# Modulated transformer block: Fourier mixing, MLP and forget-gate attention

A Trainium2 kernel in raw Bass, and a series of changes to it. Each change is traced through the code, then its result is given.

The kernel computes six modulation vectors from `c_in` and applies them around Fourier mixing and an MLP, then runs attention, for 256 rows of width 2048. The sync engine streams weight tiles into the four slots of `raw`. For a modulation tile the vector engine accumulates into a half of `scr`, and the tensor engine then sums that half over partitions with `ones`; for a matmul weight the scalar and vector engines split the tile into a high and a low part, and `half` issues three matmuls per product. Each engine runs its own program and orders itself by semaphores: `raw_loaded` and `raw_used` for tiles, `mod_read` and `mod_cols` for the modulation sums, `n_posed`, `n_scaled` and `n_low` for the transposed activations. `Tally` keeps the expected counts, inside hardware loops as well.

## The inputs

The reference program's inputs, by name, type and shape:

~~~text
x: float32 [1, 256, 2048]
c: float32 [1, 2048]
ctx: float32 [1, 256, 2048]
c_ctx: float32 [2048]
w_mod: float32 [1, 2048, 12288]
b_mod: float32 [1, 12288]
norm_g: float32 [1, 4, 2048]
w_mlp_in: float32 [1, 2048, 8192]
w_mlp_out: float32 [1, 8192, 2048]
fnet_w_out: float32 [1, 2048, 2048]
hgrn_w_in: float32 [0, 2048, 10240]
hgrn_lb: float32 [1, 2, 2048]
hgrn_gnorm: float32 [0, 128]
hgrn_w_out: float32 [0, 2048, 2048]
diff_w_qkv: float32 [0, 2048, 6144]
diff_lambda: float32 [0, 4, 128]
diff_subln: float32 [0, 256]
diff_w_out: float32 [0, 2048, 2048]
g_attn_2: float32 [1, 2048]
w_in_2: float32 [1, 2048, 6152]
b_f_2: float32 [1, 8]
g_out_sb_2: float32 [1, 1024]
g_out_fox_2: float32 [1, 1024]
w_out_2: float32 [1, 2048, 2048]
g_mlp_2: float32 [1, 2048]
w_up_2: float32 [1, 2048, 8192]
w_down_2: float32 [1, 8192, 2048]
g_final_2: float32 [2048]
~~~

## The kernel

This version passes the check below. Parts that the changes do not touch are left out, as marked.

~~~python
from collections import defaultdict
from contextlib import ExitStack, contextmanager
import numpy as np
import concourse.bass as bass
from concourse import mybir
P = 128
SEQ = 256
D = 2048
TT = SEQ // P
KT = D // P
CW = 512
NC = D // CW
HALVES = KT // 2
LEAD = 4
RAW = 4
QUARTERS = 4
HD = 128
HEADS = 8
GH = 4
GROUPS = 4
EPS = 1e-6
GROUP_DIM = 256
FG = D // GROUP_DIM
MASKED = -1e30
C_ID, C_GE, C_LE, C_ONE, C_SB, C_FOX = 0, 128, 256, 384, 512, 896
C_ALL = 1280
V_C, V_G0, V_G2, V_GA, V_GM, V_GO = (KT * i for i in range(6))
V_ALL = 6 * KT
GATE_AHEAD = 15
FNET_AFTER = range(2, 14)
SEQ_AHEAD = 5
SHIFT_AT = GATE_AHEAD + len(FNET_AFTER) - KT
MOD_AFTER = (2, 5, 8, 11, 14, 18, 22, 26)
MOD_LOOPS = KT // len(MOD_AFTER)
TURN_BANKS = (0, 1, 4, 5, 6, 7, 2, 3)
SLOTS = {5: (("z", 0),), 7: (("z", 1), ("mid", 0)), 10: (("z", 2), ("mid", 1), ("out", 0)),
         13: (("z", 3), ("mid", 2), ("out", 1)), 15: (("mid", 3), ("out", 2)), 18: (("out", 3),),
         21: (("turn", 0),), 23: (("turn", 1),)}
LAST_SLOTS = {0: (("z", 0),), 2: (("z", 1), ("mid", 0)), 4: (("z", 2), ("mid", 1), ("out", 0)),
              6: (("z", 3), ("mid", 2), ("out", 1)), 8: (("mid", 3), ("out", 2)), 9: (("out", 3),),
              11: (("turn", 0), ("turn", 1))}
OUT_ORDER = [(0, 0), (0, 1), (0, 2), (1, 0), (1, 1), (1, 2), (0, 3), (1, 3)] + \
            [(c, j) for c in (2, 3) for j in range(4)]
class Tally:
    def __init__(self):
        self.c = defaultdict(int)
        self.q, self.start, self.per = None, 0, {}
    def at(self, name, d=0):
        v = self.c[name] + d
        per = self.per.get(name, 0)
        return v if self.q is None or per == 0 else self.q * per + (v - self.start * per)
    def add(self, name, k=1):
        self.c[name] += k
    def arrived(self):
        v = 16 * (self.c["raw"] // RAW + 1)
        per = 16 * (self.per.get("raw", 0) // RAW)
        return v if self.q is None or per == 0 else self.q * per + (v - self.start * per)
    @contextmanager
    def loop(self, eng, start, stop, **per):
        before = dict(self.c)
        with eng.Fori(start, stop) as q:
            self.q, self.start, self.per = q, start, per
            yield q
        self.q, self.start, self.per = None, 0, {}
        for name in set(self.c) | set(per):
            one = self.c[name] - before.get(name, 0)
            assert one == per.get(name, 0), (name, one)
            self.c[name] = before.get(name, 0) + one * (stop - start)
def in_column(g, r):
    kind, part = divmod(g, 2)
    return kind * 3 * HEADS * HD + r * HEADS * HD + part * CW
def program(nc, x, c_in, w_mod, b_mod, norm_g, w_mlp_in, w_mlp_out, fnet_w, g_attn, w_in, b_f,
# ... lines 73 to 75 left out
    ACT = mybir.ActivationFunctionType
    ALU = mybir.AluOpType
    AX = mybir.AxisListType
    ctx = ExitStack()
    with ctx:
        def sb(name, shape, dtype=f32):
            return ctx.enter_context(nc.sbuf_tensor(name, shape, dtype))
        def sem(name):
            return ctx.enter_context(nc.semaphore(name))
# ... lines 85 to 92 left out
        grow = sb("grow", [P, D])
        scr = sb("scr", [P, 2 * D])
        extra = sb("extra", [P, 1536])
        junk = sb("junk", [P, CW])
        probs = sb("probs", [P, 2, 384])
        fin = sb("fin", [P, CW])
        cst = sb("cst", [P, C_ALL])
        cols = sb("cols", [P, V_ALL])
        silu_t = sb("silu_t", [P, 2 * KT])
        silu_c = sb("silu_c", [P, KT])
        mcol = sb("mcol", [P, 4 * KT])
        scale1 = sb("scale1", [P, KT])
        scale2 = sb("scale2", [P, KT])
        shift1 = sb("shift1", [P, KT])
        ssq = sb("ssq", [P, TT * NC])
        ms = sb("ms", [P, TT])
        sd = sb("sd", [P, TT])
        rstd = sb("rstd", [P, TT])
        wf = sb("wf", [P, KT * HEADS])
        wf_high = sb("wf_high", [P, KT * HEADS], f32r)
        wf_low = sb("wf_low", [P, KT * HEADS], f32r)
        bf = sb("bf", [P, TT * HEADS])
        fl = sb("fl", [P, TT * HEADS])
        fe = sb("fe", [P, TT * HEADS])
        csum = sb("csum", [P, TT * HEADS])
        negmax = sb("negmax", [P, TT * GH])
        psums = sb("psums", [P, TT * GH])
        precip = sb("precip", [P, TT * GH])
# ... lines 121 to 123 left out
        ps = ctx.enter_context(nc.psum_tensor("ps", [P, 8, CW], f32))
        def lin(n):
            return ps[:, 2 * (n % 2):2 * (n % 2) + 2, :]
        def side(b):
            return ps[:, 4 + b, :]
        ident = cst[:, C_ID:C_ID + P]
        ones = cst[:, C_ONE:C_ONE + P]
        h_high, h_low = h_both[:, :, 0, :], h_both[:, :, 1, :]
        def mod_acc(v):
            return scr[:, 0:D] if v in (1, 3) else scr[:, D:2 * D]
        def seq_dft(g):
            g %= SEQ_AHEAD
            if g < 2:
                return grow[:, g * D // 2:(g + 1) * D // 2].rearrange("p (d n) -> p d n", d=2)
            return acc[:, :, (g - 2) * CW:(g - 1) * CW]
        relu = scr[:, 0:TT * CW].rearrange("p (t n) -> p t n", t=TT)
        hidden = scr[:, TT * CW:2 * TT * CW].rearrange("p (t n) -> p t n", t=TT)
        tables = extra[:, :].rearrange("p (t n) -> p t n", t=2)
        turned = extra[:, 0:2 * CW].rearrange("p (b n) -> p b n", b=2)
        qT = acc[:, 0, :].rearrange("p (b h s) -> p b h s", b=2, h=GH)
        kT = acc[:, 1, :].rearrange("p (b h s) -> p b h s", b=2, h=GH)
        vv = grow[:, :].rearrange("p (b t n) -> p b t n", b=2, t=TT)
        stage = scr[:, 0:TT * CW].rearrange("p (t n) -> p t n", t=TT)
        heads = scr[:, TT * CW:2 * TT * CW].rearrange("p (t n) -> p t n", t=TT)
        normed = scr[:, 2 * TT * CW:3 * TT * CW].rearrange("p (t n) -> p t n", t=TT)
        sel = scr[0:HEADS, 3 * TT * CW:4 * TT * CW].rearrange("p (h n) -> p h n", h=HEADS)
        zs = extra[:, 0:768].rearrange("p (b n) -> p b n", b=2)
        ew = extra[:, 768:1536].rearrange("p (b n) -> p b n", b=2)
        negc = sb("negc", [HEADS, SEQ])
        raw_loaded = [sem(f"raw_loaded{i}") for i in range(RAW)]
        raw_used = sem("raw_used")
        high_ready = sem("high_ready")
        low_first = sem("low_first")
        half_used = sem("half_used")
        x_in, cst_in, dft_in, vec_in = sem("x_in"), sem("cst_in"), sem("dft_in"), sem("vec_in")
        grow_in, gate_in, sel_in = sem("grow_in"), sem("gate_in"), sem("sel_in")
        vec_turned, vec_ready = sem("vec_turned"), sem("vec_ready")
        act_link, vec_link, pool_link = sem("act_link"), sem("vec_link"), sem("pool_link")
        silu_exp, silu_ready = sem("silu_exp"), sem("silu_ready")
        acc_init = [sem(f"acc_init{v}") for v in range(6)]
        mod_read = sem("mod_read")
        mod_cols = sem("mod_cols")
        part_summed, part_read, part_cols = sem("part_summed"), sem("part_read"), sem("part_cols")
        squared = sem("squared")
        ms_ready, sd_ready, rstd_ready = sem("ms_ready"), sem("sd_ready"), sem("rstd_ready")
        yn_ready = sem("yn_ready")
        seq_done, seq_taken = sem("seq_done"), sem("seq_taken")
        scaled, dft_done = sem("scaled"), sem("dft_done")
        dft_high, dft_low = sem("dft_high"), sem("dft_low")
        acc_zero = sem("acc_zero")
        summed = sem("summed")
        up_taken, up_ready = sem("up_taken"), sem("up_ready")
# ... lines 176 to 197 left out
        def _(eng):
            t = Tally()
            def load(src, shape=None):
                slot = t.c["raw"] % RAW
                if t.c["raw"] >= RAW or t.q is not None:
                    eng.wait_ge(raw_used, t.at("raw", 1 - RAW))
                dst = raw[:, slot, :]
                if shape is not None:
                    dst = dst.rearrange("p (k n) -> p k n", k=4)
                eng.dma_start(dst, src).then_inc(raw_loaded[slot], 16)
                t.add("raw")
            def chunk(w, row, col):
                load(w[bass.ds(row, 4 * P), bass.ds(col, CW)].rearrange("(k p) n -> p k n", p=P), 4)
            def mod_tile(unit, kk):
                load(w_mod[bass.ds(kk * P, P), unit * D:(unit + 1) * D])
            eng.wait_ge(vec_in, 16 * 8)
# ... lines 214 to 231 left out
            def mlp_chunk(w1, w2, q, ch):
                step, j = divmod(ch, 4)
                if step < NC:
                    chunk(w1, j * 4 * P, q * D + step * CW)
                else:
                    chunk(w2, q * D + j * 4 * P, (step - NC) * CW)
# ... lines 238 to 271 left out
            for part in range(2):
                piece = slice(part * D // 2, (part + 1) * D // 2)
                for tt, ready in ((1, final_second), (0, final_first)):
                    eng.wait_ge(ready, part + 1)
                    eng.dma_start(outv[:, tt, piece], acc[:, tt, piece]).then_inc(out_done, 16)
            eng.wait_ge(out_done, 16 * 4)
        @block.gpsimd
        def _(eng):
            for v in range(6):
                if v >= 2:
                    eng.wait_ge(mod_read, v if v == 5 else v - 1)
                eng.memset(mod_acc(v), 0.0).then_inc(pool_link, 1)
                eng.wait_ge(pool_link, v + 1)
                eng.dma_start(mod_acc(v)[0:1, :], b_mod[0:1, v * D:(v + 1) * D]).then_inc(acc_init[v], 16)
                if v == 3:
                    eng.wait_ge(dft_done, FG)
# ... lines 288 to 296 left out
            eng.memset(acc[:, :, :], 0.0).then_inc(acc_zero, 1)
            eng.wait_ge(mod_read, 6)
            eng.wait_ge(n_posed, 2 * TT * NC)
            eng.dma_start(sel, select).then_inc(sel_in, 16)
# ... lines 301 to 303 left out
        def _(eng):
            t = Tally()
            def half(n, hh, high, low):
# ... lines 307 to 310 left out
                else:
                    t.add("raw")
                    eng.wait_ge(raw_used, t.at("raw", 0))
                for tt in range(TT):
                    for kk in range(2):
                        k = 2 * hh + kk
                        wh = w_high[:, slot, kk * CW:(kk + 1) * CW]
                        wl = w_low[:, slot, kk * CW:(kk + 1) * CW]
                        ah = high[:, k, tt * P:(tt + 1) * P]
                        al = low[:, k, tt * P:(tt + 1) * P]
                        dst = lin(n)[:, tt, :]
                        eng.matmul(dst, ah, wh, start=(k == 0), stop=False)
                        eng.matmul(dst, ah, wl, start=False, stop=False)
                        last = eng.matmul(dst, al, wh, start=False, stop=(k == KT - 1))
                last.then_inc(half_used, 1)
                t.add("half")
            def sum_partitions_to_columns(v, place):
                if place:
                    eng.wait_ge(mod_cols, t.c["mod_cols"])
                for j in range(KT):
                    last = eng.matmul(ps[:, 3, place * KT + j:place * KT + j + 1],
                                      mod_acc(v)[:, j * P:(j + 1) * P], ones[:, 0:1], start=True, stop=True)
                last.then_inc(mod_read, 1)
                t.add("mod_cols")
            def sum_scale_2_by_quarters():
                for part in range(4):
                    if part < 3:
                        eng.wait_ge(part_summed, part + 1)
                    else:
                        eng.wait_ge(raw_used, t.c["raw"])
                    for j in range(4 * part, 4 * part + 4):
                        last = eng.matmul(ps[:, TURN_BANKS[4 + part], j:j + 1],
                                          mod_acc(4)[:, j * P:(j + 1) * P], ones[:, 0:1], start=True, stop=True)
                    last.then_inc(part_read if part < 3 else mod_read, 1)
                t.add("mod_cols")
            def sum_partitions_to_rows(v):
                for j in range(NC):
                    last = eng.matmul(side(j), ones, mod_acc(v)[:, j * CW:(j + 1) * CW], start=True, stop=True)
                last.then_inc(mod_read, 1)
                t.add("mod_cols")
            def turn(dst, src):
                for b in range(4):
                    last = eng.transpose(dst[:, b * P:(b + 1) * P], src[:, b * P:(b + 1) * P], ident)
                return last
            def norm_turn(first, stop):
                for i in range(first, stop):
                    j, tt = divmod(i, TT)
                    t.add("norm")
                    eng.wait_ge(xn_ready, t.c["norm"])
                    turn(ps[:, TURN_BANKS[i], :], acc[:, tt, j * CW:(j + 1) * CW]).then_inc(n_posed, 1)
            def h_ready(hh):
                if hh % 2 == 0:
                    eng.wait_ge(n_low, t.c["norm"] - 6 + hh)
            def turn_hidden(tt, mods_read):
# ... lines 365 to 368 left out
                elif mods_read:
                    eng.wait_ge(mod_cols, mods_read)
                turn(side(0), hidden[:, tt, :]).then_inc(t_posed, 1)
                t.add("t")
            def mlp(start, stop, mods=(), mods_read=0):
                def step(n, c, high, low, first):
                    for hh in range(HALVES):
                        first(hh)
                        half(n, hh, high, low)
                        if t.c["half"] % 2 == 0 and (4 * n + hh // 2) - 2 in mods:
                            t.add("raw")
                        if 1 <= n <= NC and hh in (1, 3):
                            turn_hidden(hh // 2, mods_read)
                with t.loop(eng, start, stop, half=64, chunk=32, raw=32 + len(mods), summed=NC, up=NC, t=2 * NC):
                    for c in range(NC):
                        if c < 2:
                            eng.wait_ge(summed, t.at("summed", c - 1))
                        else:
                            eng.wait_ge(up_taken, t.at("up", -1))
                        step(c, c, h_high, h_low, h_ready if c == 0 else lambda hh: None)
                        t.add("up")
                    for c in range(NC):
                        if c < 2:
                            eng.wait_ge(up_taken, t.at("up", c - 1))
                        else:
                            eng.wait_ge(summed, t.at("summed", -1))
                        def hidden_ready(hh):
                            if c == 0 and hh % 2 == 0:
                                eng.wait_ge(t_low, t.at("t", hh + 2 - 2 * NC) if hh < 6 else t.at("t", 0))
                        step(NC + c, c, u_high, u_low, hidden_ready)
                        t.add("summed")
# ... lines 400 to 405 left out
            def over_sequence(g):
                for d in range(2):
                    k = 2 * g + d
                    for tt in range(TT):
                        last = eng.matmul(side(2 * (g % 2) + d), acc[:, tt, k * P:(k + 1) * P],
                                          tables[:, tt, 0:2 * SEQ], start=(tt == 0), stop=(tt == 1))
                last.then_inc(seq_done, 1)
# ... lines 413 to 416 left out
            for v in range(2):
                t.add("raw", KT)
                eng.wait_ge(raw_used, t.c["raw"])
                sum_partitions_to_columns(v, v)
            for g in range(FG):
# ... lines 422 to 434 left out
            eng.wait_ge(dft_low, FG)
            t.add("raw", GATE_AHEAD)
            for c in range(NC):
                if c >= 2:
# ... lines 439 to 442 left out
                    if hh % 2 and ch in FNET_AFTER:
                        t.add("raw")
                    if hh % 2 and ch == 10:
                        sum_partitions_to_rows(2)
                t.add("summed")
            t.add("raw", KT - SHIFT_AT)
            eng.wait_ge(raw_used, t.c["raw"])
            eng.wait_ge(summed, NC)
            sum_partitions_to_columns(3, 2)
            norm_turn(0, 4)
            eng.wait_ge(mod_cols, 4)
            t.add("raw", KT)
            sum_scale_2_by_quarters()
            for i in range(4, 8):
                if i < 7:
                    eng.wait_ge(part_cols, i - 3)
                else:
                    eng.wait_ge(mod_cols, 5)
                norm_turn(i, i + 1)
            mlp(0, MOD_LOOPS, MOD_AFTER)
            sum_partitions_to_rows(5)
            mlp(MOD_LOOPS, QUARTERS, mods_read=6)
            norm_turn(0, 8)
            def forget_logits():
                eng.wait_ge(f_low, 1)
                for k in range(KT):
                    piece = slice(k * HEADS, (k + 1) * HEADS)
                    both = h_both[:, k, :, :].rearrange("p e s -> p (e s)")
                    eng.matmul(side(2)[0:HEADS, :], wf_high[:, piece], both, start=(k == 0), stop=False)
# ... lines 472 to 474 left out
            def forget_turn():
                eng.wait_ge(f_rows, 1)
                for tt in range(TT):
                    last = eng.transpose(side(3)[:, tt * HEADS:(tt + 1) * HEADS], negc[:, tt * P:(tt + 1) * P],
                                         cst[0:HEADS, C_ID:C_ID + HEADS])
                last.then_inc(f_turned, 1)
            def forget_sums():
# ... lines 482 to 488 left out
                eng.matmul(col[:, HEADS:2 * HEADS], one, lf[0], start=True, stop=False)
                eng.matmul(col[:, HEADS:2 * HEADS], le, lf[1], start=False, stop=True).then_inc(c_sum, 1)
            def scores(g, i):
                n = t.c["z"]
# ... lines 493 to 545 left out
            def turn_mixed(g, tt):
# ... lines 547 to 549 left out
                else:
                    eng.wait_ge(m_scaled, 2 * g + 1)
                turn(side(0), normed[:, tt, :]).then_inc(m_posed, 1)
            def attention(g, jobs):
                for job, i in jobs:
                    {"z": scores, "mid": middle, "out": weigh_values, "turn": turn_mixed}[job](g, i)
            def turn_qk(n, tt):
# ... lines 557 to 562 left out
                if r == 0 and tt == 0 and g >= 2:
                    eng.wait_ge(m_scaled, 2 * (g - 1))
                turn(side(0), stage[:, tt, :]).then_inc(a_posed, 1)
            for n in range(3 * GROUPS):
                if n < 2:
# ... lines 568 to 601 left out
        def _(eng):
            t = Tally()
            def link(ins):
                ins.then_inc(act_link, 1)
                t.add("link")
                eng.wait_ge(act_link, t.at("link", 0))
            def high_part():
                h = t.c["high"]
                slot = t.c["raw"] % RAW
                if h % 2 == 0:
                    eng.wait_ge(raw_loaded[slot], t.arrived())
                if h >= LEAD or t.q is not None:
                    eng.wait_ge(half_used, t.at("high", 1 - LEAD))
                eng.activation(w_high[:, h % LEAD, :], raw[:, slot, (h % 2) * 2 * CW:(h % 2 + 1) * 2 * CW],
                               ACT.Copy).then_inc(high_ready, 1)
                t.add("high")
                if h % 2:
                    t.add("raw")
            def square_sum(src, column):
                if t.c["squared"] or t.q is not None:
                    eng.wait_ge(squared, t.at("squared", 0))
                t.add("squared")
                eng.activation(junk[:, :], src, ACT.Square, accum_out=ssq[:, column:column + 1])\
                   .then_inc(squared, 1)
            def step_squares(target, c, done):
                eng.wait_ge(summed, done)
                for tt in range(TT):
                    square_sum(target[:, tt, c * CW:(c + 1) * CW], tt * NC + c)
            def root():
                t.add("root")
                eng.wait_ge(ms_ready, t.c["root"])
                eng.activation(sd[:, :], ms[:, :], ACT.Sqrt).then_inc(sd_ready, 1)
            def scale_turned(i, scale, shift):
                j = i // TT
                t.add("norm")
                eng.wait_ge(n_posed, t.c["norm"])
                if t.c["norm"] > 2:
                    eng.wait_ge(n_low, t.c["norm"] - 2)
                for b in range(4):
                    k = 4 * j + b
                    src, dst = ps[:, TURN_BANKS[i], b * P:(b + 1) * P], turned[:, i % 2, b * P:(b + 1) * P]
                    if shift is None:
                        last = eng.activation(dst, src, ACT.Copy, scale=scale[:, k:k + 1])
                    else:
                        last = eng.activation(dst, src, ACT.Identity, scale=scale[:, k:k + 1],
                                              bias=shift[:, k:k + 1])
                last.then_inc(n_scaled, 1)
            def residual_squares():
                for i in range(TT * NC):
                    tt, j = divmod(i, NC)
                    t.add("x_updated")
                    eng.wait_ge(x_updated, t.c["x_updated"])
                    square_sum(xs[:, tt, j * CW:(j + 1) * CW], i)
            def mlp_body(target, mods=(), ahead=True):
                for y in range(64):
                    if y < 60 or ahead:
# ... lines 658 to 688 left out
            eng.wait_ge(vec_ready, 1)
            eng.activation(silu_t[:, 0:KT], cols[:, V_C:V_C + KT], ACT.Exp, scale=-1.0).then_inc(silu_exp, 1)
            eng.wait_ge(x_in, 16)
            for i in range(TT * NC):
# ... lines 693 to 704 left out
            eng.wait_ge(seq_taken, SEQ_AHEAD)
            eng.wait_ge(mod_cols, 2)
            def scale_and_shift(g):
                if g >= SEQ_AHEAD:
# ... lines 709 to 722 left out
            for g in range(FG):
# ... lines 724 to 726 left out
                eng.activation(h_high[:, 2 * g:2 * g + 2, :],
                               lin(g)[:, 0, :].rearrange("p (e s) -> p e s", e=2), ACT.Copy).then_inc(dft_high, 1)
            t.add("raw", 2 * KT + GATE_AHEAD)
            def fnet_high():
                high_part()
                if t.c["high"] % 2 == 0 and t.c["high"] // 2 - 1 in FNET_AFTER:
                    t.add("raw")
# ... lines 734 to 737 left out
                    fnet_high()
                if y % HALVES == 7:
                    t.add("done", 8)
                    t.add("summed")
                    step_squares(acc, y // HALVES, t.c["summed"])
            t.add("raw", KT - SHIFT_AT + KT)
            root()
            residual_squares()
            root()
            eng.wait_ge(mod_cols, 4)
            for i in range(TT * NC):
                if i % 2 == 0:
                    eng.wait_ge(part_cols, i // 2 + 1) if i < 6 else eng.wait_ge(mod_cols, 5)
                scale_turned(i, scale2, mcol[:, 2 * KT:3 * KT])
                if i % 2:
                    high_part()
            with t.loop(eng, 0, MOD_LOOPS, high=64, raw=32 + len(MOD_AFTER), t=2 * NC, done=64, up=NC, summed=NC,
                        squared=TT * NC):
                mlp_body(acc, MOD_AFTER)
            for q in range(MOD_LOOPS, QUARTERS):
                mlp_body(acc)
            root()
            residual_squares()
            root()
            for i in range(TT * NC):
                scale_turned(i, cols[:, V_GA:V_GA + KT], None)
            def take_qkv(n):
                g, r = divmod(n, 3)
# ... lines 766 to 776 left out
            def forget_high():
                eng.wait_ge(f_raw, 48)
                eng.activation(wf_high[:, :], wf[:, :], ACT.Copy).then_inc(f_high, 1)
            def forget_gate():
                eng.wait_ge(f_logit, 1)
                link(eng.activation(fe[:, :], fl[:, :], ACT.Abs))
                link(eng.activation(fe[:, :], fe[:, :], ACT.Exp, scale=-1.0))
                eng.activation(fe[:, :], fe[:, :], ACT.Ln, bias=1.0).then_inc(f_exp, 1)
# ... lines 785 to 811 left out
            def head_root(g, i):
                if i == 3:
                    eng.wait_ge(hms_ready, g + 1)
                    eng.activation(hsd[:, :], hms[:, :], ACT.Sqrt).then_inc(hsd_ready, 1)
# ... lines 816 to 824 left out
            def attention(g, jobs):
                for job, i in jobs:
                    {"z": score_logs, "mid": take_middle, "out": head_root, "turn": take_mixed}[job](g, i)
# ... lines 828 to 859 left out
        def _(eng):
            t = Tally()
            def link(ins):
                ins.then_inc(vec_link, 1)
                t.add("link")
                eng.wait_ge(vec_link, t.at("link", 0))
            def low_part():
                h = t.c["low"]
                slot = t.c["raw"] % RAW
                piece = slice((h % 2) * 2 * CW, (h % 2 + 1) * 2 * CW)
                eng.wait_ge(high_ready, t.at("low", 1))
                eng.tensor_tensor(w_low[:, h % LEAD, :], raw[:, slot, piece], w_high[:, h % LEAD, :].bitcast(f32),
                                  ALU.subtract).then_inc(raw_used if h % 2 else low_first, 1)
                t.add("low")
                if h % 2:
                    t.add("raw")
            def mod_tile(v, kk):
                slot = t.c["raw"] % RAW
                eng.wait_ge(raw_loaded[slot], t.arrived())
                if t.c["raw"]:
                    eng.wait_ge(raw_used, t.at("raw", 0))
                eng.scalar_tensor_tensor(out=mod_acc(v), in0=raw[:, slot, :], scalar=silu_c[:, bass.ds(kk, 1)],
                                         in1=mod_acc(v), op0=ALU.mult, op1=ALU.add).then_inc(raw_used, 1)
                t.add("raw")
            def mod_columns(v, place):
                eng.wait_ge(mod_read, v + 1)
                col = mcol[:, place * KT:(place + 1) * KT]
                src = ps[:, 3, place * KT:(place + 1) * KT]
                if place == 0:
                    link(eng.tensor_copy(col, src))
                    eng.tensor_scalar(shift1[:, :], col, float(SEQ), None, ALU.mult).then_inc(mod_cols, 1)
                elif place == 2:
                    eng.tensor_copy(col, src).then_inc(mod_cols, 1)
                else:
                    eng.scalar_tensor_tensor(out=scale1[:, :], in0=src, scalar=1.0, in1=cols[:, V_G0:V_G0 + KT],
                                             op0=ALU.add, op1=ALU.mult).then_inc(mod_cols, 1)
            def mod_rows(v, loads):
                eng.wait_ge(mod_read, v + 1)
                eng.wait_ge(grow_in, 16 * loads)
                for j in range(NC):
                    piece = grow[:, j * CW:(j + 1) * CW]
                    ins = eng.tensor_tensor(piece, side(j), piece, ALU.mult)
                return ins
            def mean_square():
                t.add("root")
                eng.wait_ge(squared, t.c["squared"])
                link(eng.tensor_reduce(ms[:, :], ssq[:, :].rearrange("p (t c) -> p t c", t=TT), AX.X, ALU.add))
                eng.tensor_scalar(ms[:, :], ms[:, :], 1.0 / D, EPS, ALU.mult, ALU.add).then_inc(ms_ready, 1)
            def invert():
                eng.wait_ge(sd_ready, t.c["root"])
                eng.reciprocal(rstd[:, :], sd[:, :]).then_inc(rstd_ready, 1)
                eng.wait_ge(rstd_ready, t.c["root"])
            def gate(c):
                eng.wait_ge(squared, t.c["squared"])
                if t.c["gated"]:
                    eng.wait_ge(gated, t.c["gated"])
                piece = acc[:, :, c * CW:(c + 1) * CW]
                row = grow[:, c * CW:(c + 1) * CW].unsqueeze(1).to_broadcast([P, TT, CW])
                eng.tensor_tensor(piece, piece, row, ALU.mult).then_inc(gated, 1)
                t.add("gated")
            def update(i):
# ... lines 921 to 924 left out
                eng.scalar_tensor_tensor(out=piece, in0=acc[:, tt, j * CW:(j + 1) * CW], scalar=rstd[:, tt:tt + 1],
                                         in1=piece, op0=ALU.mult, op1=ALU.add).then_inc(x_updated, 1)
                t.add("squared")
                t.add("updated")
            def normalize(i):
                j, tt = divmod(i, TT)
                piece = slice(j * CW, (j + 1) * CW)
                if i == 0 and t.c["updated"]:
                    eng.wait_ge(x_updated, t.c["updated"])
                eng.tensor_scalar(acc[:, tt, piece], xs[:, tt, piece], rstd[:, tt:tt + 1], None, ALU.mult)\
                   .then_inc(xn_ready, 1)
            def split_h(i):
                j, tt = divmod(i, TT)
                t.add("norm")
                src = turned[:, i % 2, :].rearrange("p (b n) -> p b n", b=4)
                high = h_high[:, 4 * j:4 * j + 4, tt * P:(tt + 1) * P]
                eng.wait_ge(n_scaled, t.c["norm"])
                eng.tensor_copy(high, src).then_inc(n_high, 1)
                eng.wait_ge(n_high, t.c["norm"])
                eng.tensor_tensor(h_low[:, 4 * j:4 * j + 4, tt * P:(tt + 1) * P], src, high.bitcast(f32),
                                  ALU.subtract).then_inc(n_low, 1)
# ... lines 946 to 952 left out
            def add_step(target, n, c):
# ... lines 954 to 960 left out
                t.add("squared", TT)
            def gain(c):
                eng.wait_ge(summed, t.at("summed", 0))
                row = grow[:, c * CW:(c + 1) * CW].unsqueeze(1).to_broadcast([P, TT, CW])
                eng.tensor_tensor(acc[:, :, c * CW:(c + 1) * CW], xs[:, :, c * CW:(c + 1) * CW], row, ALU.mult)\
                   .then_inc(final_gained, 1)
            def mlp_body(target, q=0, mods=(), ahead=True, after=None):
                for y in range(64):
                    if y < 60 or ahead:
# ... lines 970 to 989 left out
            eng.wait_ge(vec_turned, 1)
            eng.tensor_copy(cols[:, :], side(0)[:, 0:V_ALL]).then_inc(vec_ready, 1)
            eng.wait_ge(silu_exp, 1)
            eng.wait_ge(vec_ready, 1)
            link(eng.tensor_scalar(silu_t[:, KT:2 * KT], silu_t[:, 0:KT], 1.0, None, ALU.add))
            link(eng.reciprocal(silu_t[:, 0:KT], silu_t[:, KT:2 * KT]))
            link(eng.tensor_tensor(silu_c[:, :], silu_t[:, 0:KT], cols[:, V_C:V_C + KT], ALU.mult))
            eng.wait_ge(acc_init[0], 16)
            for i in range(2 * RAW):
                mod_tile(0, i)
                if i == 2 * RAW - 2:
                    t.add("squared", TT * NC)
                    mean_square()
            invert()
            with t.loop(eng, 2, KT // RAW, raw=RAW) as q:
                for i in range(RAW):
                    mod_tile(0, q * RAW + i)
            eng.wait_ge(acc_init[1], 16)
            for i in range(2 * RAW):
                mod_tile(1, i)
                if i == 2 * RAW - 1:
                    mod_columns(0, 0)
            with t.loop(eng, 2, KT // RAW, raw=RAW) as q:
                for i in range(RAW):
                    mod_tile(1, q * RAW + i)
            eng.wait_ge(acc_init[2], 16)
            for i in range(GATE_AHEAD):
                mod_tile(2, i)
                if i == 2:
                    mod_columns(1, 1)
                g = i - (GATE_AHEAD - FG)
                if g >= 0:
                    eng.wait_ge(dft_high, g + 1)
                    eng.tensor_tensor(h_low[:, 2 * g:2 * g + 2, :],
                                      lin(g)[:, 0, :].rearrange("p (e s) -> p e s", e=2),
                                      h_high[:, 2 * g:2 * g + 2, :].bitcast(f32), ALU.subtract).then_inc(dft_low, 1)
            behind = [(2, kk) for kk in range(GATE_AHEAD, KT)] + [(3, kk) for kk in range(KT)]
            def next_tile():
                v, kk = behind.pop(0)
                if kk == 0:
                    eng.wait_ge(acc_init[v], 16)
                if (v, kk) == (4, KT - 1):
                    last_scale_tile()
                else:
                    mod_tile(v, kk)
            for y in range(-LEAD, NC * HALVES):
                if y < NC * HALVES - LEAD:
                    low_part()
                    ch = t.c["low"] // 2 - 1
                    if t.c["low"] % 2 == 0 and ch in FNET_AFTER:
                        next_tile()
                elif y < NC * HALVES - 1:
                    next_tile()
                if y < 0:
                    continue
                c, hh = divmod(y, HALVES)
                if hh == 7:
                    t.add("done", 8)
                    add_step(None, c, c)
                if y == 2 * 10 + 3:
                    mod_rows(2, 1).then_inc(mod_cols, 1)
                    eng.wait_ge(mod_cols, 3)
                if y in (25, 27):
                    gate((y - 25) // 2)
            def last_scale_tile():
                slot = t.c["raw"] % RAW
                eng.wait_ge(raw_loaded[slot], t.arrived())
                eng.wait_ge(raw_used, t.c["raw"])
                for part in range(4):
                    piece = slice(part * CW, (part + 1) * CW)
                    sums = mod_acc(4)[:, piece]
                    eng.scalar_tensor_tensor(out=sums, in0=raw[:, slot, piece], scalar=silu_c[:, KT - 1:KT],
                                             in1=sums, op0=ALU.mult, op1=ALU.add)\
                       .then_inc(part_summed if part < 3 else raw_used, 1)
                t.add("raw")
            behind += [(4, kk) for kk in range(KT)]
            left = len(behind)
            for i in range(left):
                next_tile()
                if i == 0:
                    gate(NC - 2)
                elif i == 1:
                    gate(NC - 1)
                    mean_square()
# ... lines 1074 to 1077 left out
                elif i == 12:
                    mean_square()
                elif i == 13:
                    invert()
                if 13 <= i < 17:
                    for piece in range(TT):
                        normalize(TT * (i - 13) + piece)
                if i == left - KT + 1:
                    mod_columns(3, 2)
            for part in range(4):
                piece = slice(part * KT // 4, (part + 1) * KT // 4)
                eng.wait_ge(part_read, part + 1) if part < 3 else eng.wait_ge(mod_read, 5)
                eng.scalar_tensor_tensor(out=scale2[:, piece], in0=ps[:, TURN_BANKS[4 + part], piece], scalar=1.0,
                                         in1=cols[:, V_G2:V_G2 + KT][:, piece], op0=ALU.add, op1=ALU.mult)\
                   .then_inc(part_cols if part < 3 else mod_cols, 1)
            for i in range(TT * NC):
                split_h(i)
                if i % 2:
                    low_part()
            eng.wait_ge(acc_init[5], 16)
            eng.wait_ge(acc_zero, 1)
            with t.loop(eng, 0, MOD_LOOPS, low=64, raw=32 + len(MOD_AFTER), t=2 * NC, done=64, squared=TT * NC,
                        summed=NC) as q:
                mlp_body(acc, q, MOD_AFTER)
            mod_rows(5, 2).then_inc(mod_cols, 1)
            for q in range(MOD_LOOPS, QUARTERS - 1):
                mlp_body(acc)
            eng.wait_ge(mod_cols, 6)
            mlp_body(acc, after=gate)
            mean_square()
# ... lines 1108 to 1111 left out
            def forget_low():
                eng.wait_ge(f_high, 1)
                eng.tensor_tensor(wf_low[:, :], wf[:, :], wf_high[:, :].bitcast(f32), ALU.subtract)\
                   .then_inc(f_low, 1)
            def forget_rows():
                eng.wait_ge(f_sum, 1)
                link(eng.tensor_copy(negc[:, :], side(2)[0:HEADS, 0:SEQ]))
                eng.tensor_tensor(negc[:, :], side(2)[0:HEADS, SEQ:2 * SEQ], negc[:, :], ALU.add)\
                   .then_inc(f_rows, 1)
            def forget_logit():
                eng.wait_ge(f_turned, 1)
                eng.tensor_tensor(fl[:, :], side(3)[:, 0:TT * HEADS], bf[:, :], ALU.add).then_inc(f_logit, 1)
            def forget_gate():
                eng.wait_ge(f_exp, 1)
                eng.scalar_tensor_tensor(out=fl[:, :], in0=fl[:, :], scalar=0.0, in1=fe[:, :],
                                         op0=ALU.min, op1=ALU.subtract).then_inc(f_ready, 1)
            def forget_sums():
                eng.wait_ge(c_sum, 1)
                eng.tensor_scalar(negc[:, :], side(3)[0:HEADS, 0:SEQ], -1.0, None, ALU.mult)
                eng.tensor_copy(csum[:, :], side(3)[:, SEQ:SEQ + TT * HEADS]).then_inc(c_ready, 1)
            def turned_qk(n, tt):
                g, r = divmod(n, 3)
                t.add("a")
                eng.wait_ge(a_posed, t.c["a"])
                dst = (qT, kT)[r][:, g % 2, :, tt * P:(tt + 1) * P]
                eng.tensor_copy(dst, side(0).rearrange("p (h n) -> p h n", h=GH)).then_inc(a_turned, 1)
            def mask_scores(g, i):
                n = t.c["z"]
# ... lines 1140 to 1170 left out
            def take_out(g, i):
# ... lines 1172 to 1186 left out
                if i == GH - 1:
# ... lines 1188 to 1193 left out
                    link(eng.tensor_reduce(hms[:, :], flat, AX.X, ALU.add))
                    eng.tensor_scalar(hms[:, :], hms[:, :], 1.0 / HD, EPS, ALU.mult, ALU.add).then_inc(hms_ready, 1)
                    eng.wait_ge(hsd_ready, g + 1)
                    link(eng.reciprocal(hrs[:, :], hsd[:, :]))
                    eng.tensor_tensor(flat, src, hrs[:, :].unsqueeze(2).to_broadcast([P, TT * GH, HD]), ALU.mult)\
                       .then_inc(mixed_ready, 1)
            def take_mixed(g, tt):
                src = fin[:, :].rearrange("p (b n) -> p b n", b=4)
                high = u_high[:, 4 * g:4 * g + 4, tt * P:(tt + 1) * P]
                eng.wait_ge(m_scaled, 2 * g + tt + 1)
                eng.tensor_copy(high, src).then_inc(m_high, 1)
                eng.wait_ge(m_high, 2 * g + tt + 1)
                eng.tensor_tensor(u_low[:, 4 * g:4 * g + 4, tt * P:(tt + 1) * P], src, high.bitcast(f32),
                                  ALU.subtract).then_inc(m_low, 1)
            def attention(g, jobs):
                for job, i in jobs:
                    {"z": mask_scores, "mid": take_middle, "out": take_out, "turn": take_mixed}[job](g, i)
                for job, i in jobs:
                    if job == "z":
                        keep_logs(g, i)
# ... lines 1214 to 1246 left out
            for part in range(2):
                piece = acc[:, 1, part * D // 2:(part + 1) * D // 2]
                eng.tensor_scalar(piece, piece, rstd[:, 1:2], None, ALU.mult).then_inc(final_second, 1)
def shape_constants():
    i, j = np.arange(P)[:, None], np.arange(P)[None, :]
# ... lines 1252 to 1263 left out
def kernel(x, c, ctx, c_ctx, w_mod, b_mod, norm_g, w_mlp_in, w_mlp_out, fnet_w_out, hgrn_w_in, hgrn_lb,
# ... lines 1265 to 1279 left out
    for name, a in given:
        arrays[f"in_{name}"] = a
        args.append(nc.dram_tensor(f"in_{name}", a.shape, mybir.dt.from_np(a.dtype), kind="ExternalInput").ap())
    args.append(nc.dram_tensor("out_x", (SEQ, D), mybir.dt.float32, kind="ExternalOutput").ap())
# ... lines 1284 to 1287 left out
~~~

## The check

Each version is built for the chip and then run in the instruction-level simulator with its race detector on. The run must end, and the outputs must be finite and agree with the reference within bounds. A version can fail by a data race (a PSUM bank conflict among them), a semaphore race, a deadlock, NaN or inf, wrong values, a read of memory that it has not written, or a refusal by the build. The simulator fills memory that was never written with NaN and refuses most reads of bytes that still belong to an earlier tile.

## Change 1, to the kernel above

This one passes the check and is taken as given; a later change starts from it.

~~~diff
--- before.py
+++ after.py
@@ -744,10 +744,8 @@
             root()
             residual_squares()
             root()
-            eng.wait_ge(mod_cols, 4)
+            eng.wait_ge(mod_cols, 5)
             for i in range(TT * NC):
-                if i % 2 == 0:
-                    eng.wait_ge(part_cols, i // 2 + 1) if i < 6 else eng.wait_ge(mod_cols, 5)
                 scale_turned(i, scale2, mcol[:, 2 * KT:3 * KT])
                 if i % 2:
                     high_part()
@@ -891,7 +889,8 @@
                 elif place == 2:
                     eng.tensor_copy(col, src).then_inc(mod_cols, 1)
                 else:
-                    eng.scalar_tensor_tensor(out=scale1[:, :], in0=src, scalar=1.0, in1=cols[:, V_G0:V_G0 + KT],
+                    dst, gain = (scale1, V_G0) if place == 1 else (scale2, V_G2)
+                    eng.scalar_tensor_tensor(out=dst[:, :], in0=src, scalar=1.0, in1=cols[:, gain:gain + KT],
                                              op0=ALU.add, op1=ALU.mult).then_inc(mod_cols, 1)
             def mod_rows(v, loads):
                 eng.wait_ge(mod_read, v + 1)
~~~

## Change 2, on top of change 1

This one passes the check and is taken as given; a later change starts from it.

~~~diff
--- before.py
+++ after.py
@@ -26,7 +26,7 @@
 C_ALL = 1280
 V_C, V_G0, V_G2, V_GA, V_GM, V_GO = (KT * i for i in range(6))
 V_ALL = 6 * KT
-GATE_AHEAD = 15
+GATE_AHEAD = 10
 FNET_AFTER = range(2, 14)
 SEQ_AHEAD = 5
 SHIFT_AT = GATE_AHEAD + len(FNET_AFTER) - KT
@@ -163,7 +163,6 @@
         acc_init = [sem(f"acc_init{v}") for v in range(6)]
         mod_read = sem("mod_read")
         mod_cols = sem("mod_cols")
-        part_summed, part_read, part_cols = sem("part_summed"), sem("part_read"), sem("part_cols")
         squared = sem("squared")
         ms_ready, sd_ready, rstd_ready = sem("ms_ready"), sem("sd_ready"), sem("rstd_ready")
         yn_ready = sem("yn_ready")
@@ -332,17 +331,6 @@
                                       mod_acc(v)[:, j * P:(j + 1) * P], ones[:, 0:1], start=True, stop=True)
                 last.then_inc(mod_read, 1)
                 t.add("mod_cols")
-            def sum_scale_2_by_quarters():
-                for part in range(4):
-                    if part < 3:
-                        eng.wait_ge(part_summed, part + 1)
-                    else:
-                        eng.wait_ge(raw_used, t.c["raw"])
-                    for j in range(4 * part, 4 * part + 4):
-                        last = eng.matmul(ps[:, TURN_BANKS[4 + part], j:j + 1],
-                                          mod_acc(4)[:, j * P:(j + 1) * P], ones[:, 0:1], start=True, stop=True)
-                    last.then_inc(part_read if part < 3 else mod_read, 1)
-                t.add("mod_cols")
             def sum_partitions_to_rows(v):
                 for j in range(NC):
                     last = eng.matmul(side(j), ones, mod_acc(v)[:, j * CW:(j + 1) * CW], start=True, stop=True)
@@ -449,16 +437,12 @@
             eng.wait_ge(raw_used, t.c["raw"])
             eng.wait_ge(summed, NC)
             sum_partitions_to_columns(3, 2)
-            norm_turn(0, 4)
-            eng.wait_ge(mod_cols, 4)
+            norm_turn(0, 7)
             t.add("raw", KT)
-            sum_scale_2_by_quarters()
-            for i in range(4, 8):
-                if i < 7:
-                    eng.wait_ge(part_cols, i - 3)
-                else:
-                    eng.wait_ge(mod_cols, 5)
-                norm_turn(i, i + 1)
+            eng.wait_ge(raw_used, t.c["raw"])
+            sum_partitions_to_columns(4, 3)
+            eng.wait_ge(mod_cols, 5)
+            norm_turn(7, 8)
             mlp(0, MOD_LOOPS, MOD_AFTER)
             sum_partitions_to_rows(5)
             mlp(MOD_LOOPS, QUARTERS, mods_read=6)
@@ -1004,17 +988,17 @@
                 for i in range(RAW):
                     mod_tile(0, q * RAW + i)
             eng.wait_ge(acc_init[1], 16)
-            for i in range(2 * RAW):
+            for i in range(RAW):
                 mod_tile(1, i)
-                if i == 2 * RAW - 1:
+                if i == 1:
                     mod_columns(0, 0)
-            with t.loop(eng, 2, KT // RAW, raw=RAW) as q:
+            with t.loop(eng, 1, KT // RAW, raw=RAW) as q:
                 for i in range(RAW):
                     mod_tile(1, q * RAW + i)
             eng.wait_ge(acc_init[2], 16)
             for i in range(GATE_AHEAD):
                 mod_tile(2, i)
-                if i == 2:
+                if i == 0:
                     mod_columns(1, 1)
                 g = i - (GATE_AHEAD - FG)
                 if g >= 0:
@@ -1027,10 +1011,7 @@
                 v, kk = behind.pop(0)
                 if kk == 0:
                     eng.wait_ge(acc_init[v], 16)
-                if (v, kk) == (4, KT - 1):
-                    last_scale_tile()
-                else:
-                    mod_tile(v, kk)
+                mod_tile(v, kk)
             for y in range(-LEAD, NC * HALVES):
                 if y < NC * HALVES - LEAD:
                     low_part()
@@ -1050,17 +1031,6 @@
                     eng.wait_ge(mod_cols, 3)
                 if y in (25, 27):
                     gate((y - 25) // 2)
-            def last_scale_tile():
-                slot = t.c["raw"] % RAW
-                eng.wait_ge(raw_loaded[slot], t.arrived())
-                eng.wait_ge(raw_used, t.c["raw"])
-                for part in range(4):
-                    piece = slice(part * CW, (part + 1) * CW)
-                    sums = mod_acc(4)[:, piece]
-                    eng.scalar_tensor_tensor(out=sums, in0=raw[:, slot, piece], scalar=silu_c[:, KT - 1:KT],
-                                             in1=sums, op0=ALU.mult, op1=ALU.add)\
-                       .then_inc(part_summed if part < 3 else raw_used, 1)
-                t.add("raw")
             behind += [(4, kk) for kk in range(KT)]
             left = len(behind)
             for i in range(left):
@@ -1083,12 +1053,7 @@
                         normalize(TT * (i - 13) + piece)
                 if i == left - KT + 1:
                     mod_columns(3, 2)
-            for part in range(4):
-                piece = slice(part * KT // 4, (part + 1) * KT // 4)
-                eng.wait_ge(part_read, part + 1) if part < 3 else eng.wait_ge(mod_read, 5)
-                eng.scalar_tensor_tensor(out=scale2[:, piece], in0=ps[:, TURN_BANKS[4 + part], piece], scalar=1.0,
-                                         in1=cols[:, V_G2:V_G2 + KT][:, piece], op0=ALU.add, op1=ALU.mult)\
-                   .then_inc(part_cols if part < 3 else mod_cols, 1)
+            mod_columns(4, 3)
             for i in range(TT * NC):
                 split_h(i)
                 if i % 2:
~~~

## Change 3, on top of change 2

~~~diff
--- before.py
+++ after.py
@@ -998,7 +998,7 @@
             eng.wait_ge(acc_init[2], 16)
             for i in range(GATE_AHEAD):
                 mod_tile(2, i)
-                if i == 0:
+                if i == 2:
                     mod_columns(1, 1)
                 g = i - (GATE_AHEAD - FG)
                 if g >= 0:
~~~

The change moves the vector engine's call `mod_columns(1, 1)` from after the first tile of vector 2 to after the third. Two things are to be checked: whether `mod_cols` reaches two before the vector engine waits on a `dft_high` count that depends on it, and whether the three `mod_tile(2, i)` calls ahead of it can finish without that count.

In the version it starts from, `GATE_AHEAD` is 10 and `FG` is 8, so `g` equals `i - 2` and the first `eng.wait_ge(dft_high, g + 1)` falls at `i == 2`. In that trip the order is `mod_tile(2, 2)`, `mod_columns(1, 1)`, then the wait for 1. The scalar engine passes `eng.wait_ge(mod_cols, 2)` before its loop over `g`. The moved call needs `mod_read` at 2, which the tensor engine raises after `raw_used` at 32 and `mod_cols` at 1. Those come from the 32 tiles of vectors 0 and 1 and from `mod_columns(0, 0)`, all earlier on the vector engine. So the second increment of `mod_cols` is issued ahead of the first `dft_high` wait.

The three tiles are numbers 32, 33 and 34 of `raw`. `load` waits for `raw_used` at 29, 30 and 31, and `mod_tile` for 32, 33 and 34, each count raised by the preceding tiles. `acc_init[2]` needs `mod_read` at 1 and gpsimd's own `pool_link`. The tiles write `scr[:, D:2 * D]`, while vector 1 is being summed from `scr[:, 0:D]`. They finish without any `dft_high` count.

Verdict: it passes the check.

Result: the version passed the check.

## Change 4, to the kernel above

~~~diff
--- before.py
+++ after.py
@@ -333,13 +333,14 @@
                 last.then_inc(mod_read, 1)
                 t.add("mod_cols")
             def sum_scale_2_by_quarters():
+                eng.wait_ge(mod_cols, t.c["mod_cols"])
                 for part in range(4):
                     if part < 3:
                         eng.wait_ge(part_summed, part + 1)
                     else:
                         eng.wait_ge(raw_used, t.c["raw"])
                     for j in range(4 * part, 4 * part + 4):
-                        last = eng.matmul(ps[:, TURN_BANKS[4 + part], j:j + 1],
+                        last = eng.matmul(ps[:, 3, 3 * KT + j:3 * KT + j + 1],
                                           mod_acc(4)[:, j * P:(j + 1) * P], ones[:, 0:1], start=True, stop=True)
                     last.then_inc(part_read if part < 3 else mod_read, 1)
                 t.add("mod_cols")
@@ -449,16 +450,11 @@
             eng.wait_ge(raw_used, t.c["raw"])
             eng.wait_ge(summed, NC)
             sum_partitions_to_columns(3, 2)
-            norm_turn(0, 4)
-            eng.wait_ge(mod_cols, 4)
+            norm_turn(0, 7)
             t.add("raw", KT)
             sum_scale_2_by_quarters()
-            for i in range(4, 8):
-                if i < 7:
-                    eng.wait_ge(part_cols, i - 3)
-                else:
-                    eng.wait_ge(mod_cols, 5)
-                norm_turn(i, i + 1)
+            eng.wait_ge(mod_cols, 5)
+            norm_turn(7, 8)
             mlp(0, MOD_LOOPS, MOD_AFTER)
             sum_partitions_to_rows(5)
             mlp(MOD_LOOPS, QUARTERS, mods_read=6)
@@ -1087,7 +1083,7 @@
             for part in range(4):
                 piece = slice(part * KT // 4, (part + 1) * KT // 4)
                 eng.wait_ge(part_read, part + 1) if part < 3 else eng.wait_ge(mod_read, 5)
-                eng.scalar_tensor_tensor(out=scale2[:, piece], in0=ps[:, TURN_BANKS[4 + part], piece], scalar=1.0,
+                eng.scalar_tensor_tensor(out=scale2[:, piece], in0=ps[:, 3, 3 * KT:4 * KT][:, piece], scalar=1.0,
                                          in1=cols[:, V_G2:V_G2 + KT][:, piece], op0=ALU.add, op1=ALU.mult)\
                    .then_inc(part_cols if part < 3 else mod_cols, 1)
             for i in range(TT * NC):
~~~

The change moves the quartered sums for `scale2` into bank 3 of `ps` for both writer and reader, and runs `norm_turn(0, 7)` before them. Two things are to be checked: whether `norm_turn(7, 8)` writes bank 3 only after its last quarter is read, and whether the vector engine's read of one quarter is ordered against the matmuls writing later quarters of that bank.

The fourth quarter's read waits for `mod_read` at 5 and raises `mod_cols` to 5, and it is last of the four in the vector engine's strict FIFO queue. `norm_turn(7, 8)`, which writes bank 3, follows `eng.wait_ge(mod_cols, 5)`. That reuse is ordered. The added wait is for 4, so the read of place 2 is also over before the first quarter.

All four quarters now share bank 3. On the vector engine `last_scale_tile` raises `part_summed` to 1, 2 and 3 before the loop that reads the quarters starts. The tensor engine writes columns 48–51, raises `part_read` to 1, and goes on to columns 52–55 and 56–59 on `part_summed` at 2 and 3 alone; no wait on `part_cols` lies between. The vector engine's read of columns 48–51 waits for `part_read` at 1 only. The matmuls with `j` from 4 to 11 and that read are thus unordered, on all 128 partitions.

Disjoint columns do not help: the PSUM page of the Trainium skill makes bank and 32-partition quadrant the unit of collision, reads included, and a colliding read returns wrong data.

Verdict: it fails with a data race.

Result: the version failed with a data race.

~~~text
PsumBankConflict: PSUM bank conflict (core 0): DVE READ(ps) and the earlier PE WRITE(ps) both use PSUM bank 3, partitions 0-31, and nothing orders them: the earlier instruction is PE instruction #573 and engine DVE is only synchronized with PE instructions through #565. Two engines may not access one 2048-byte PSUM bank within the same 32-partition quadrant at the same time, reads included and whether or not their bytes overlap (here partitions 0-127 on PE and 0-127 on DVE): the bank is one single-ported RAM per partition and the hardware does not arbitrate. On trn2 the NEFF runs to completion and NRT reports TRAINIUM_NC_ERROR_TYPE_PSUM_COLLISION (NRT_EXEC_COMPLETED_WITH_ERR, code 1004), a colliding read can return corrupted data and a colliding Activation or DVE write is mostly dropped; measured for every pairing of a PE write, an Activation read or write and a DVE read or write in one block, clean across quadrants and across banks. Order the two with a semaphore wait, or put them on different banks. (neuron-cc's scheduler fences such pairs, in a pass concourse does not run; Tile serializes the accesses to each PSUM bank.)
[cut]
~~~

## Change 5, to the kernel above

~~~diff
--- before.py
+++ after.py
@@ -1005,11 +1005,11 @@
                 for i in range(RAW):
                     mod_tile(0, q * RAW + i)
             eng.wait_ge(acc_init[1], 16)
-            for i in range(2 * RAW):
+            for i in range(RAW):
                 mod_tile(1, i)
-                if i == 2 * RAW - 1:
+                if i == 1:
                     mod_columns(0, 0)
-            with t.loop(eng, 2, KT // RAW, raw=RAW) as q:
+            with t.loop(eng, 1, KT // RAW, raw=RAW) as q:
                 for i in range(RAW):
                     mod_tile(1, q * RAW + i)
             eng.wait_ge(acc_init[2], 16)
~~~

The change calls `mod_columns(0, 0)` after the second tile of vector 1 instead of the eighth, and starts the loop over the remaining tiles at 1. Two things are to be checked: whether the semaphore counts that `Tally` forms inside that loop match the tiles already taken, and whether `mod_read` can reach one with only two tiles of vector 1 consumed.

When the loop opens, sixteen tiles of vector 0 and four of vector 1 are taken, so `c["raw"]` is 20. With `start` 1 and `per` 4, `at("raw")` gives `4 * q + 16 + i`, which is 20 for the first tile at `q == 1`. `arrived()` gives `16 * q + 80`, which is 96 at `q == 1`: six loads of 16 per slot, and tiles 20 to 23 are the sixth in their slots. The trips `q` = 1, 2, 3 take `kk` from 4 to 15, and on exit the count is 20 + 4 × 3 = 32. Every tile is taken once, with its own counts.

For vector 0 the tensor engine waits for `raw_used` at 16, then runs `sum_partitions_to_columns(0, 0)`, which for place 0 has no `mod_cols` wait, and raises `mod_read` to 1. Sixteen is reached with vector 0's own tiles, so two tiles of vector 1 are more than needed.

Bank 3 stays ordered after the move: the sums of vector 1 wait for `mod_cols` at 1, which follows the `tensor_copy` from columns 0 to 15.

Verdict: it passes the check.

Result: the version passed the check.
